# A change to a kernel

A Trainium2 kernel in raw Bass. Each change is traced through the code before it is run; then its result is given, and at the end why.

## The inputs

From the reference program:

~~~python
D_MODEL = 1024
BATCH = 1
SEQ = 256
DEPTH = 1
D_MIX = D_MODEL
HEAD_DIM = 64
MLSTM_HEADS = (D_MIX // 2) // HEAD_DIM
MOBA_HEADS = (D_MIX // 2) // HEAD_DIM
MLSTM_WIDTH = MLSTM_HEADS * HEAD_DIM
MOBA_WIDTH = MOBA_HEADS * HEAD_DIM
MLSTM_CHUNK = 128
CONV_WIDTH = 4
MOBA_BLOCK = 256
MOBA_TOPK = 3
MOBA_Q_CHUNK = 64
N_EXPERTS = 32
TOP_K = 4
D_FF = D_MODEL
SWIGLU_LIMIT = 7.0
SWIGLU_ALPHA = 1.702
PLE_DIM = 256
RMS_EPS = 1e-6
PROJ_COLS = 4 * MLSTM_WIDTH + 2 * MLSTM_HEADS + 3 * MOBA_WIDTH
kernel_name = "hymba_mlstm_moba_moe_block"
_drawn_inputs = setup_inputs
def setup_inputs(seed: int = 0) -> dict:
    key = jax.random.key(seed)
    ks = jax.random.split(key, 24)
    L = DEPTH
    def nrm(k, shape, scale):
        return jax.random.normal(k, shape, jnp.float32) * scale
    return {
        "x": nrm(ks[0], (BATCH, SEQ, D_MODEL), 1.0),
        "p": nrm(ks[1], (DEPTH, BATCH, SEQ, PLE_DIM), 1.0),
        "mix_norm_g": 1.0 + nrm(ks[2], (L, D_MODEL), 0.02),
        "w_in": nrm(ks[3], (L, D_MODEL, PROJ_COLS), D_MODEL ** -0.5),
        "conv_w": nrm(ks[4], (L, CONV_WIDTH, 2 * MLSTM_WIDTH), CONV_WIDTH ** -0.5),
        "conv_b": nrm(ks[5], (L, 2 * MLSTM_WIDTH), 0.02),
        "igate_b": nrm(ks[6], (L, MLSTM_HEADS), 0.1),
        "fgate_b": jnp.linspace(3.0, 6.0, MLSTM_HEADS, dtype=jnp.float32) + nrm(ks[7], (L, MLSTM_HEADS), 0.1),
        "mlstm_head_g": 1.0 + nrm(ks[8], (L, MLSTM_HEADS, HEAD_DIM), 0.02),
        "q_norm_g": 1.0 + nrm(ks[9], (L, HEAD_DIM), 0.02),
        "k_norm_g": 1.0 + nrm(ks[10], (L, HEAD_DIM), 0.02),
        "w_out": nrm(ks[11], (L, D_MIX, D_MODEL), D_MIX ** -0.5),
        "ffn_norm_g": 1.0 + nrm(ks[12], (L, D_MODEL), 0.02),
        "w_router": nrm(ks[13], (L, D_MODEL, N_EXPERTS), D_MODEL ** -0.5),
        "b_router": nrm(ks[14], (L, N_EXPERTS), 0.01),
        "w_gate_up": nrm(ks[15], (L, N_EXPERTS, D_MODEL, 2 * D_FF), D_MODEL ** -0.5),
        "b_gate_up": nrm(ks[16], (L, N_EXPERTS, 2 * D_FF), 0.02),
        "w_down": nrm(ks[17], (L, N_EXPERTS, D_FF, D_MODEL), D_FF ** -0.5),
        "b_down": nrm(ks[18], (L, N_EXPERTS, D_MODEL), 0.02),
        "ple_norm_g": 1.0 + nrm(ks[19], (L, D_MODEL), 0.02),
        "w_ple_gate": nrm(ks[20], (L, D_MODEL, D_MODEL), D_MODEL ** -0.5),
        "w_ple_proj": nrm(ks[21], (L, PLE_DIM, D_MODEL), PLE_DIM ** -0.5),
    }
def setup_inputs(seed=0):
    import zlib
    import numpy as np
    out = dict(_drawn_inputs(seed))
    spreads = {}
    factors = {'igate_b': 64.0,
     'q_norm_g': 4.822,
     'b_gate_up': 5.928,
     'b_down': 6.833,
     'ple_norm_g': 46.166}
    for name, (base, spread) in spreads.items():
        noise = np.random.default_rng([zlib.crc32(name.encode()), seed]).standard_normal(out[name].shape)
        drawn = base * np.exp(spread * noise) if base else spread * noise
        out[name] = __import__('jax').numpy.asarray(drawn.astype(out[name].dtype))
    for name, factor in factors.items():
        out[name] = (out[name] * factor).astype(out[name].dtype)
    return out
~~~

## The kernel

This version passes the check below. Parts that the changes do not touch are left out, as marked.

~~~python
from contextlib import ExitStack
import concourse.bass as bass
from concourse import mybir
F32 = mybir.dt.float32
I32 = mybir.dt.int32
U32 = mybir.dt.uint32
ALU = mybir.AluOpType
ACT = mybir.ActivationFunctionType
AX = mybir.AxisListType
P = 128
EPS = 1e-6
LIMIT = 7.0
# ... lines 13 to 15 left out
RING = 11
X_SLOT = 10
SLOTS = 64
def hybrid_layer(nc, x, p, mix_norm_g, w_in, conv_w, conv_b, igate_b, fgate_b, mlstm_head_g, q_norm_g,
                 k_norm_g, w_out, ffn_norm_g, w_router, b_router, w_gate_up, b_gate_up, w_down, b_down,
                 ple_norm_g, w_ple_gate, w_ple_proj, out):
    S, D = x.shape[1:]
    H, DH = mlstm_head_g.shape[1:]
    E = w_router.shape[2]
    PLE = p.shape[3]
    K = D // P
    TT = S // P
    W = H * DH
    CONV = conv_w.shape[1]
    PAIRS = E // 2
    NB = 512
# ... lines 32 to 35 left out
    CHUNK_QK, CHUNK_WO_B, CHUNK_WO_A = 3, 7, 8
# ... lines 37 to 41 left out
    MOE_SLOT = [3, 4, 5, 6, 0, 9, 1, 7, 2, 8, X_SLOT]
# ... lines 43 to 47 left out
    PER_PASS = PER_PAIR * PAIRS
# ... lines 49 to 57 left out
    ROUNDS = PAIRS
    assert S == 2 * P and D == 2 * NB and W == NB and 2 * DH == P and PLE == 2 * P and E == 32
    assert RING == len(MOE_SLOT) and X_SLOT == RING - 1
# ... lines 61 to 63 left out
    CHUNKS = [(pair,) + part for pair in range(PAIRS) for part in (LAST_STREAM if pair == PAIRS - 1 else STREAM)]
# ... lines 65 to 68 left out
    for n in range(POSITIONS + FINALS):
        if n < RING:
            SLOT_OF.append(MOE_SLOT[n])
        else:
            idle = {s: max(i for i in range(n) if SLOT_OF[i] == s) for s in MOE_SLOT
                    if s != X_SLOT and (n <= PLE_AT or s != SLOT_OF[PLE_AT])}
# ... lines 75 to 80 stand in the diff
        def sb(name, shape, dt=F32):
            return ctx.enter_context(nc.sbuf_tensor(name, shape, dt))
        def sem(name):
            return ctx.enter_context(nc.semaphore(name))
        hu = ctx.enter_context(nc.psum_tensor("hu", [P, 4, NB], F32))
        po = ctx.enter_context(nc.psum_tensor("po", [P, 2, NB], F32))
        aux = ctx.enter_context(nc.psum_tensor("aux", [P, 2, NB], F32))
# ... lines 88 to 92 left out
        g_perm = sb("g_perm", [P, K])
# ... lines 94 to 152 left out
        h2 = xs
# ... lines 154 to 157 left out
        before, ones = (early[:, 6 * TRI + 4 * S + i * P:6 * TRI + 4 * S + (i + 1) * P] for i in range(2))
        arow, mrow, negm, negmt, zrow = (early[0:H, 6 * TRI + i * S:6 * TRI + (i + 1) * S] for i in range(5))
        xg = num_xg[:, VX:VX + K * P].rearrange("p (k s) -> p k s", k=K)
        onehot = num_xg[:, NB:NB + S].rearrange("p (t e s) -> p t e s", t=TT, e=2)
# ... lines 162 to 168 left out
        xg0 = early[:, 2048:2048 + K * P].rearrange("p (k s) -> p k s", k=K)
# ... lines 170 to 194 left out
        ring_full = [sem(f"ring_full{i}") for i in range(RING)]
# ... lines 196 to 220 left out
        xs_ready = sem("xs_ready")
# ... lines 222 to 276 left out
        part_loaded = [sem(f"part_loaded{i}") for i in range(len(SPLIT))]
# ... lines 278 to 286 left out
        keep_ready = sem("keep_ready")
        onehot_ready = sem("onehot_ready")
        ghot_ready = sem("ghot_ready")
        ghotT_ps = sem("ghotT_ps")
# ... lines 291 to 296 stand in the diff
        gated_ready = sem("gated_ready")
        act_ready = sem("act_ready")
        actT_ps = sem("actT_ps")
        actT_ready = sem("actT_ready")
# ... lines 301 to 317 left out
        def wait_chunk(eng, n):
            eng.wait_ge(ring_full[PRE_SLOT[n]], 16 * PRE_SLOT[:n + 1].count(PRE_SLOT[n]))
        def wait_position(eng, ps, m):
            slot_m = SLOT_OF[m]
            in_pass = SLOT_OF[:POSITIONS].count(slot_m)
# ... lines 323 to 329 stand in the diff
            eng.wait_ge(half_loaded, ps * (16 * len(HALVED)) + 16 * (HALVED.index(m) + 1))
        def wait_part(eng, ps, pair, kind, e, part):
            eng.wait_ge(chunk_done, ps * PER_PASS + (MOE0 + CHUNKS.index((pair, kind, e, part)) + 1))
        def wait_released(eng, ps, m):
            if AT[m] is None:
                eng.wait_ge(ple_ready, ps * QUADS + QUADS)
            else:
                eng.wait_ge(chunk_done, ps * PER_PASS + (MOE0 + CHUNKS.index(AT[m]) + 1))
        def occupant(m):
            return max(i for i in range(min(m, POSITIONS)) if SLOT_OF[i] == SLOT_OF[m])
        def wait_final_chunk(eng, npass, c):
            slot_c = SLOT_OF[POSITIONS + c]
            in_pass = SLOT_OF[:POSITIONS].count(slot_c)
            eng.wait_ge(ring_full[slot_c], npass * (16 * in_pass) + 16 * (PRE_SLOT.count(slot_c) + 1))
# ... lines 344 to 349 left out
        def wait_job(eng, j):
            if last_of_chunk(j):
                eng.wait_ge(chunk_done, JOB_CHUNK[j] + 1)
            else:
                eng.wait_ge(job_ps, sum(not last_of_chunk(i) for i in range(j + 1)))
        def selections(pair):
            return pair + 1 + (pair >= NEXT_PAIR)
        def gathers(pair):
            return 2 + 2 * selections(pair - 1) if pair else 2
        QUAD_BANKS = [hu[:, 2, :], hu[:, 3, :], po[:, 0, :], po[:, 1, :]]
        def moe_slot(m):
            return arena[:, 0:4096] if SLOT_OF[m] == X_SLOT else ring[:, SLOT_OF[m], :]
# ... lines 362 to 364 left out
        LAST_BANKS = [aux[:, 0, :], aux[:, 1, :], hu[:, 1, :], po[:, 0, :]]
        FIN = [(0, 0, NB), (1, 0, NB), (2, 0, NB), (3, 0, NB // 2), (3, NB // 2, NB)]
        def fin_bank(q, lo, hi):
            return (po[:, 1, :] if lo else LAST_BANKS[q])[:, lo:hi]
        def out_bank(q, lo):
            return po[:, 0, :] if lo else hu[:, q, :]
# ... lines 371 to 376 left out
        def _(sp):
            sp.dma_start(xt[:, 0, :], x_src[:, 0, :]).then_inc(x_loaded[0], 16)
            def load(n, dst, src):
                if n >= 6:
                    sp.wait_ge(chunk_done, n - 6 + 1)
                sp.dma_start(dst, src).then_inc(ring_full[PRE_SLOT[n]], 16)
# ... lines 383 to 388 left out
            for n in range(1, len(SECTIONS)):
                load(n, slot(n, NB, K), w_in_k[:, :, SECTIONS[n]:SECTIONS[n] + NB])
                if n == 5:
                    sp.dma_start(pt_in[:], p_src).then_inc(late_loaded, 16)
                    sp.dma_start(g_head[:], mlstm_head_g[0].rearrange("h d -> (h d)")
                                 .rearrange("(o n) -> o n", o=1).to_broadcast([P, W])).then_inc(late_loaded, 16)
                    sp.dma_start(g_perm[:], ffn_norm_g[0].rearrange("(q k) -> q k", k=K)).then_inc(late_loaded, 16)
                    sp.dma_start(brb[:], b_router.to_broadcast([P, E])).then_inc(late_loaded, 16)
# ... lines 397 to 403 left out
            sp.dma_start(negbc.rearrange("p h s -> p (h s)"), negm_d.rearrange("h s -> (h s)").rearrange("(o n) -> o n", o=1)
                         .to_broadcast([P, H * S])).then_inc(negbc_loaded, 16)
            load(CHUNK_WO_A, slot(CHUNK_WO_A, D, 4), w_out_k[:, 0:4, :])
            def load_position(m):
                dst = moe_slot(m)
                full = ring_full[SLOT_OF[m]]
# ... lines 410 to 427 left out
            def load_second_half(m):
# ... lines 429 to 435 left out
                sp.dma_start(ring[:, SLOT_OF[m], rest:4 * D], src[:, rest:4 * D]).then_inc(ring_full[SLOT_OF[m]], 16)
            def load_columns(m, lo, hi, full):
                pair, kind, e, part = AT[m]
                expert = 2 * pair + e
                src = dn_src[expert, part, :, :] if kind else gu_src[expert, part, :, :]
                sp.dma_start(moe_slot(m)[:, lo:hi], src[:, lo:hi]).then_inc(full, 16)
            def refill(ps, m):
                if m == RING:
                    sp.wait_ge(half_done, ps * 3 + 1)
                    load_columns(m, 0, D, refill_quarter)
                    sp.wait_ge(half_done, ps * 3 + 2)
                elif m == RING + 1:
                    sp.wait_ge(half_done, ps * 3 + 3)
                    load_columns(m, 0, 2 * D, next_half)
                    wait_released(sp, ps, occupant(m))
                    load_columns(m, 2 * D, 4 * D, ring_full[SLOT_OF[m]])
# ... lines 452 to 457 left out
                if m in HALVED:
                    load_second_half(m)
            FREED = {3: 4, 4: 5, 5: 6, 6: 7, 0: 7, 1: 8}
            for m in range(RING):
# ... lines 462 to 467 stand in the diff
                    load_position(m)
                    sp.wait_ge(mscore_ps, H // 2)
                    load_columns(SPLIT[0], 2 * D, 4 * D, part_loaded[0])
                elif MOE_SLOT[m] == 7:
                    sp.wait_ge(hm_ready, 2)
                    load_position(m)
                    load_columns(SPLIT[1], 2 * D, 4 * D, part_loaded[1])
# ... lines 475 to 487 stand in the diff
            npass = sp.value_load(npass_i[0:1, 0:1], min_val=1, max_val=S // SLOTS)
            with sp.If(npass > 1):
                with sp.Fori(1, npass) as ps:
                    sp.wait_ge(y_done, ps * (QUADS * ROUNDS) + QUADS)
# ... lines 492 to 496 left out
                    for m in range(RING, POSITIONS):
                        if m == RING + X_SLOT:
                            wait_released(sp, ps, X_SLOT)
# ... lines 500 to 502 left out
            for c in range(2):
                wait_released(sp, npass - 1, occupant(POSITIONS + c))
                sp.dma_start(final_slot(c, D, 4), w_pg_k[:, 4 * c:4 * c + 4, :]).then_inc(ring_full[SLOT_OF[POSITIONS + c]], 16)
            for i, (q, lo, hi) in enumerate(FIN):
                sp.wait_ge(fin_step, 2 * i + 2)
                sp.dma_start(quad(out_dst, q)[:, lo:hi], quad(xs, q)[:, lo:hi]).then_inc(stored, 16)
            sp.wait_ge(stored, 16 * len(FIN))
        @block.gpsimd
        def _(pool):
# ... lines 512 to 549 left out
            def mask_decay(h):
                pool.wait_ge(dmat_ready, h + 1)
                d = decays[:, h % 4, :].rearrange("p (b s) -> p b s", b=3)[:, 0:3:2, :]
                g.tensor_tensor(d, d, tri[:].rearrange("p (o s) -> p o s", o=1).to_broadcast([P, 2, P]),
                                ALU.mult).then_inc(dmask_ready, 1)
# ... lines 555 to 559 left out
            def output_gain(tt):
                pool.wait_ge(og_ready, tt + 1)
                g.tensor_tensor(og[:, tt, :], og[:, tt, :], g_head[:], ALU.mult).then_inc(ogg_ready, 1)
# ... lines 563 to 581 left out
            g.tensor_tensor(w_r[:], w_r[:], cols[:, :, 9:10].to_broadcast([P, K, E]), ALU.mult).then_inc(wr_ready, 1)
        @block.tensor
        def _(pe):
            mm = nc.tensor.matmul
# ... lines 586 to 597 left out
            def job(j):
                n = JOB_CHUNK[j]
                bank = hu[:, j % 2, :]
# ... lines 601 to 615 left out
            def w_out_part(q, ks, lo=0, hi=NB):
                tt, b = divmod(q, HALVES)
                bank = out_bank(q, lo)
# ... lines 619 to 675 left out
            mm(aux[0:E + H, 0, 0:S], sel_part[:], gpart, start=True, stop=True).then_inc(gate_ps, 1)
# ... lines 677 to 686 left out
            pe.wait_ge(xs_ready, TT)
# ... lines 688 to 724 left out
            def moba_values(i):
# ... lines 726 to 730 left out
                bank = aux[:, 1, :] if i % 2 else hu[:, 3, :]
# ... lines 732 to 759 left out
            def mlstm_num(h):
# ... lines 761 to 768 left out
                bank = aux[:, h % 2, :]
                mm(bank[:, 0:n], s[:, 0:P], vx[:, 0, h, :], start=True, stop=True)
                mm(bank[:, n:2 * n], s[:, P:S], vx[:, 0, h, :], start=True, stop=False)
                mm(bank[:, n:2 * n], s[:, S:TRI], vx[:, 1, h, :], start=False, stop=True).then_inc(num_ps, 1)
            def output_transposes(grp, bank):
                pe.wait_ge(hm_ready, grp + 1)
                for j in range(2):
                    for tt in range(TT):
                        c = grp * S + j * P
                        last = tr(bank[:, j * S + tt * P:j * S + (tt + 1) * P], hm[:, tt, c:c + P], ident[:])
# ... lines 779 to 791 left out
            wait_chunk(pe, CHUNK_WO_B)
# ... lines 793 to 815 left out
            def quad_transposes(q, bank, js=range(4)):
                for j in js:
                    last = tr(bank[:, j * P:(j + 1) * P], quad(xt, q)[:, j * P:(j + 1) * P], ident[:])
                last.then_inc(xq_ps, 1)
            def logit_parts(tt, ks=range(K)):
                for k in ks:
                    c = 32 * (k % 4)
                    last = mm(aux[c:c + E, tt, 0:P], w_r[:, k, :], x2T[:, tt, k, :], start=(k < 4),
                              stop=(k >= 4), skip_group_check=True)
                return last
            def logits(tt):
                pe.wait_ge(lpart_ready, tt + 1)
                mm(aux[:, tt, P:P + E], lpart[:, tt * P:(tt + 1) * P], sel_part[:, 0:E], start=True, stop=True).then_inc(logit_ps, 1)
            def gather_part(tt, ks):
                for k in ks:
                    last = mm(hu[:, 2 + k // 4, (k % 4) * P:(k % 4 + 1) * P], h2[:, tt, k * P:(k + 1) * P],
                              onehot[:, tt, :, :].rearrange("p e s -> p (e s)"), start=(tt == 0 and k % 4 == 0), stop=(tt == 1),
                              skip_group_check=True)
                return last
            def counts_here():
                pe.wait_ge(mask_ready, 1)
                pe.wait_ge(count_consts, 3)
                pe.wait_ge(hmT_ready, 2)
                mm(po[:, 0, 0:E], before[:], mask[:, 0, :], start=True, stop=True).then_inc(pos_ps, 1)
# ... lines 840 to 866 left out
            mm(po[:, 1, 0:E], ones[:], mask[:, 0, :], start=True, stop=False, skip_group_check=True)
            pe.wait_ge(onehot_ready, 1)
            logits(1)
            pe.wait_ge(xs_ready, TT + 1)
            gather_part(0, range(0, 6))
            pe.wait_ge(mask_ready, 2)
            mm(po[:, 1, 0:E], before[:], mask[:, 1, :], start=False, stop=True, skip_group_check=True).then_inc(pos_ps, 1)
# ... lines 874 to 881 stand in the diff
                        last = mm(bank[:, (k % 4) * P:(k % 4 + 1) * P], h2[:, tt, k * P:(k + 1) * P],
                                  onehot[:, tt, :, :].rearrange("p e s -> p (e s)"), start=(tt == 0), stop=(tt == TT - 1))
                last.then_inc(xg_ps, 1)
            def scatter_expert(q, e, bank, more=False):
                tt, n = divmod(q, HALVES)
                r = slice(n * SLOTS, (n + 1) * SLOTS)
                return mm(bank, ghotT[r, e, tt * P:(tt + 1) * P], out_s[e][r, :], start=(e == 0), stop=(e == 1 and not more))
            def scatter(tt, biases):
                for e in range(2):
                    for n in range(HALVES):
                        last = scatter_expert(HALVES * tt + n, e, aux[:, n, :], biases)
                if biases:
                    for n in range(HALVES):
                        last = mm(aux[:, n, :], gatesT[:, tt * P:(tt + 1) * P], bias[64:64 + E, n * NB:(n + 1) * NB],
                                  start=False, stop=True)
                last.then_inc(scatter_ps, 1)
            def embedding_transposes():
                pe.wait_ge(late_loaded, LATE)
                for k in range(PLE // P):
                    for tt in range(TT):
                        last = tr(aux[:, 1, k * S + tt * P:k * S + tt * P + P], pt_in[:, tt, k * P:(k + 1) * P], ident[:])
                last.then_inc(pT_ps, 1)
            def ple(q):
                tt, n = divmod(q, HALVES)
                for k in range(PLE // P):
                    last = mm(aux[:, n, :], pT[:, k, tt * P:(tt + 1) * P], w_pp[:, k, n * NB:(n + 1) * NB],
                              start=(k == 0), stop=(k == PLE // P - 1))
                last.then_inc(ple_ps, 1)
            def expert_rows(part, expert):
                return sel_part[32 * part:32 * part + E, expert:expert + 1].to_broadcast([E, SLOTS])
            def up_bias(e, expert, first):
                for b in range(2):
                    for n in range(HALVES):
                        mm(hu[n * SLOTS:(n + 1) * SLOTS, 2 * e + b, :], expert_rows(b, expert),
                           bias[32 * b:32 * b + E, n * NB:(n + 1) * NB], start=first, stop=False, skip_group_check=True)
            def up_block(e, rows_of, w, k, first, halves=range(2)):
                for b in halves:
                    for n in range(HALVES):
                        o = k % 2 * 2 * D + b * D + n * NB
                        last = mm(hu[n * SLOTS:(n + 1) * SLOTS, 2 * e + b, :], rows_of[:, k, e * SLOTS:(e + 1) * SLOTS],
                                  w[:, o:o + NB], start=first, stop=(k == K - 1), skip_group_check=True)
# ... lines 923 to 927 left out
            def gate_rows():
                for tt in range(TT):
                    last = mm(aux[64:64 + E, 0, tt * P:(tt + 1) * P], gates[:, tt, :], ident[:], start=True, stop=True)
# ... lines 931 to 937 left out
            def down_rows(expert, h, w, bank, fs):
                for f in fs:
                    for n in range(HALVES):
                        o = f * D + n * NB
                        actT = gated(expert).rearrange("p (f s) -> p f s", s=P)
                        last = mm(bank[n * SLOTS:(n + 1) * SLOTS, :], actT[:, f, h * SLOTS:(h + 1) * SLOTS], w[:, o:o + NB],
# ... lines 944 to 947 left out
            with pe.Fori(0, npass) as ps:
                for pair in range(PAIRS):
                    pairs = ps * PAIRS
                    experts = ps * (2 * PAIRS)
                    def up_chunk(e, c):
                        m = position(pair, 0, e, c)
                        if m in HALVED:
                            wait_half(pe, ps, m)
                        wait_position(pe, ps, m)
                        if m == RING + 1:
                            pe.wait_ge(next_half, ps * 16 + 16)
                        w = moe_slot(m)
                        rows_of = xg if pair else xg0
                        first = c == 0 and (e == 1 or pair == 0)
                        if m == 0:
                            for b in range(2):
                                up_block(e, rows_of, w, 0, first, [b]).then_inc(half_done, 1)
                        else:
                            last = up_block(e, rows_of, w, 2 * c, first)
                        if m == 1:
                            last.then_inc(half_done, 1)
                        up_block(e, rows_of, w, 2 * c + 1, False).then_inc(chunk_done, 1)
                        if c == 2 and e == 0 and pair == 0:
                            up_bias(0, 0, False)
                    def down_chunk(e, h, bank):
                        m = position(pair, 1, e, h)
                        w = moe_slot(m)
                        if m in HALVED:
# ... lines 976 to 978 left out
                            down_rows(2 * pair + e, h, w, bank, range(0, 2))
                            rest = 2
                            if m == POSITIONS - 1:
                                rest = 3
                                pe.wait_ge(quarter_loaded, ps * 16 + 16)
                                down_rows(2 * pair + e, h, w, bank, range(2, rest))
                            wait_position(pe, ps, m)
                            last = down_rows(2 * pair + e, h, w, bank, range(rest, 4))
                        elif m in (POSITIONS - 4, POSITIONS - 3):
                            pe.wait_ge(early_half[m - (POSITIONS - 4)], ps * 16 + 16)
                            down_rows(2 * pair + e, h, w, bank, range(0, 2))
                            wait_position(pe, ps, m)
                            last = down_rows(2 * pair + e, h, w, bank, range(2, 4))
                        else:
                            wait_position(pe, ps, m)
                            last = down_rows(2 * pair + e, h, w, bank, range(4))
                        last.then_inc(chunk_done, 1)
                    def ple_quad(q):
# ... lines 997 to 1006 stand in the diff
                        pe.wait_ge(ghotT_ready, pairs + pair)
# ... lines 1008 to 1015 stand in the diff
                    if pair:
                        pe.wait_ge(ghot_ready, pairs + (pair + 1))
                        ghot_transposes()
                    up_chunk(0, 3)
                    up_chunk(1, 0)
# ... lines 1021 to 1028 left out
                    if pair < PAIRS - 1:
# ... lines 1030 to 1041 left out
                        if pair == NEXT_PAIR:
                            pe.wait_ge(onehot_ready, pairs + (selections(pair) + 1))
                            pe.wait_ge(y_done, ps * (QUADS * ROUNDS) + (pair * QUADS + QUADS))
                            for c in range(2):
                                gather_half(c, aux[:, c, :])
                        up_chunk(1, 1)
                        if pair == PLE_PAIR:
                            ple_quad(2)
                        up_chunk(1, 2)
                        if pair == PLE_PAIR:
                            ple_quad(3)
                        up_chunk(1, 3)
                        pe.wait_ge(onehot_ready, pairs + (selections(pair) + 2))
                        if pair == PLE_PAIR:
# ... lines 1056 to 1061 stand in the diff
                        for c in range(2):
                            gather_half(c, aux[:, c, :])
                        pe.wait_ge(act_ready, experts + (2 * pair + 2))
                        act_transposes(2 * pair + 1)
# ... lines 1066 to 1073 left out
                    else:
                        for c in range(1, 4):
                            up_chunk(1, c)
# ... lines 1077 to 1094 left out
                pe.wait_ge(out_s_ready, experts + 2 * PAIRS)
# ... lines 1096 to 1103 left out
            def gate_blocks(q, lo, hi, ks):
                tt, n = divmod(q, HALVES)
                for k in ks:
# ... lines 1107 to 1110 left out
                    last = mm(fin_bank(q, lo, hi), x3T[:, k, tt * P:(tt + 1) * P],
                              final_slot(k // 4, D, 4)[:, k % 4, n * NB + lo:n * NB + hi],
# ... lines 1113 to 1122 left out
            for q, lo, hi in FIN[HALVES:]:
                gate_blocks(q, lo, hi, range(K)).then_inc(fin_ps, 1)
        @block.vector
        def _(dve):
# ... lines 1127 to 1141 left out
            def scaled(tt):
# ... lines 1143 to 1145 left out
                v.tensor_tensor(hT[:, :, r], rawT[:, :, r],
                                hu[:, 3, r].rearrange("p (o t) -> p o t", o=1).to_broadcast([P, K, P]), ALU.mult)\
                 .then_inc(xs_ready, 1)
# ... lines 1149 to 1151 left out
            v.tensor_copy(gpart, aux[:, 1, 0:S]).then_inc(gpart_ready, 1)
            dve.wait_ge(gpart_ready, 1)
            v.tensor_tensor(gpart, gpart, hu[:, 3, 0:S], ALU.mult).then_inc(gpart_ready, 1)
# ... lines 1155 to 1158 left out
            def normed_half(i):
# ... lines 1160 to 1173 left out
                else:
                    v.tensor_tensor(out, q, inv, ALU.mult).then_inc(normed_ready, 1)
            def normed_transposed(i):
                dve.wait_ge(normT_ps, i + 1)
                j, tt = 4 * (i // 2), i % 2
                v.tensor_scalar(bqT[:, j:j + 4, tt * P:(tt + 1) * P],
                                aux[:, i % 2, :].rearrange("p (j t) -> p j t", j=4),
                                cols[:, 0, 7 + i // 2:8 + i // 2], DH ** -0.5 if i < 2 else 1.0,
                                ALU.mult, ALU.mult).then_inc(bqT_ready, 1)
# ... lines 1183 to 1211 left out
            def moba_max(h):
# ... lines 1213 to 1215 left out
                v.scalar_tensor_tensor(out=b, in0=dist[:], scalar=slope, in1=po[:, h % 2, 0:TRI],
                                       op0=ALU.mult, op1=ALU.add).then_inc(bias_ready, 1)
# ... lines 1218 to 1221 left out
            def normalised(h):
# ... lines 1223 to 1226 left out
                for tt, (lo, hi) in enumerate(((0, P), (P, TRI))):
                    v.tensor_scalar(smat[:, h % 2, lo:hi], smat[:, h % 2, lo:hi], inv[:, tt:tt + 1], None,
                                    ALU.mult).then_inc(pn_ready, 1)
            def convolved(h):
# ... lines 1231 to 1234 left out
                for back in range(1, CONV):
                    dve.wait_ge(conv_step, CONV * h + back)
                    v.scalar_tensor_tensor(out=qkT[:, h, back:S], in0=src[:, 0:S - back],
                                           scalar=cols[:, h, 5 - back:6 - back], in1=qkT[:, h, back:S],
                                           op0=ALU.mult, op1=ALU.add).then_inc(conv_step, 1)
# ... lines 1240 to 1249 left out
            def residual(q):
# ... lines 1251 to 1254 left out
                for lo, hi, added in ((0, NB // 2, half_added), (NB // 2, NB, y_done)):
                    if lo:
                        dve.wait_ge(chunk_done, CHUNK_WO_A + 1)
                    v.tensor_tensor(quad(xt, q)[:, lo:hi], quad(xt, q)[:, lo:hi], out_bank(q, lo)[:, lo:hi], ALU.add).then_inc(added, 1)
# ... lines 1259 to 1263 left out
            def mlstm_output(grp):
# ... lines 1265 to 1286 left out
                v.tensor_tensor(h3, h3, g3, ALU.mult).then_inc(hm_ready, 1)
# ... lines 1288 to 1293 left out
            def tile_sum(tt):
# ... lines 1295 to 1298 left out
                first = 38 if tt else c
                v.tensor_tensor(stat[:, 2 + tt:3 + tt], stat[:, first:first + 1], stat[:, c + 1:c + 2], ALU.add).then_inc(sum_ready, 1)
# ... lines 1301 to 1303 left out
            def route_tile(tt):
# ... lines 1305 to 1315 left out
                v.tensor_scalar(stat[:, 32 + tt:33 + tt], top[:, tt, 0:1], -1.0, None, ALU.mult).then_inc(negtop_ready, 1)
# ... lines 1317 to 1333 left out
            def weighted_scores(h):
# ... lines 1335 to 1338 left out
                v.scalar_tensor_tensor(out=smat[:, h % 2, :], in0=po[:, h % 2, 0:TRI], scalar=DH ** -0.5,
                                       in1=decays[:, h % 4, :], op0=ALU.mult, op1=ALU.mult).then_inc(smat_ready, 1)
# ... lines 1341 to 1368 left out
            def one_hot(first):
                v.tensor_tensor(onehot, iota_s[:].rearrange("p (a b s) -> p a b s", a=1, b=1).to_broadcast([P, TT, 2, SLOTS]),
                                posm[:, :, first].rearrange("p t (e o) -> p t e o", o=1).to_broadcast([P, TT, 2, SLOTS]),
# ... lines 1372 to 1374 left out
            routed(v.scalar_tensor_tensor(out=cnt[:, 4:4 + S // SLOTS], in0=thresholds[:], scalar=cnt[:, 0:1],
                                          in1=iota_s[:, 0:S // SLOTS], op0=ALU.is_lt, op1=ALU.mult))
            v.tensor_reduce(npass_i[:], cnt[0:1, 4:4 + S // SLOTS], AX.X, ALU.max).then_inc(npass_ready, 1)
            routed(v.tensor_scalar(posm[:, :, E:E + 2], posm[:, :, 0:2], -float(SLOTS), None, ALU.add), False)
            def gathered(count, banks, rows_of):
                for c in range(2):
                    dve.wait_ge(xg_ps, count + (c + 1))
# ... lines 1382 to 1388 stand in the diff
            routed(v.reciprocal(stat[:, 36:38], stat[:, 34:36]))
            for tt in range(TT):
# ... lines 1391 to 1396 stand in the diff
                    v.tensor_tensor(quad(xt, q), quad(xt, q), banks[q], ALU.add).then_inc(y_done, 1)
            dve.wait_ge(npass_ready, 1)
            npass = dve.value_load(npass_i[0:1, 0:1], min_val=1, max_val=S // SLOTS)
            with dve.Fori(0, npass) as ps:
                for pair in range(PAIRS):
                    pairs = ps * PAIRS
                    experts = ps * (2 * PAIRS)
                    def gated_selection():
                        for tt in range(TT):
                            for e in range(2):
                                n = 2 * pair + e
                                last = v.tensor_scalar(ghot[:, tt, e, :, :],
                                                       iota_s[:].rearrange("p (r s) -> p r s", r=1).to_broadcast([P, 2, SLOTS]),
                                                       posm[:, tt, n:n + 1], gates[:, tt, n:n + 1], ALU.is_equal, ALU.mult)
                        last.then_inc(ghot_ready, 1)
                    def activation(e):
# ... lines 1413 to 1421 left out
                        v.tensor_tensor(glu, glu, hu[:, 2 * e, :], ALU.mult).then_inc(gated_ready, 1)
                        dve.wait_ge(lin_ready, experts + (n + 1))
                        dve.wait_ge(gated_ready, experts + (n + 1))
                        v.scalar_tensor_tensor(out=glu, in0=lin, scalar=1.0, in1=glu,
                                               op0=ALU.add, op1=ALU.mult).then_inc(act_ready, 1)
                    if pair:
                        wait_part(dve, ps, pair - 1, 1, 1, 1)
                        dve.wait_ge(ghotT_ps, pairs + pair)
# ... lines 1430 to 1435 stand in the diff
                        one_hot(slice(first, first + 2))
                    if pair == 1:
                        dve.wait_ge(keep_ready, ps * 2 + 1)
                        for tt in range(TT):
                            dve.wait_ge(x_loaded[tt], ps * 16 + 16)
                            dve.wait_ge(scatter_ps, ps * (TT * ROUNDS) + (tt + 1))
                            for n in range(HALVES):
                                q = tt * HALVES + n
                                v.scalar_tensor_tensor(out=quad(xt, q), in0=quad(xt, q), scalar=keep, in1=aux[:, n, :],
                                                       op0=ALU.mult, op1=ALU.add).then_inc(base_done, 1)
                            for n in range(HALVES):
                                q = tt * HALVES + n
                                dve.wait_ge(base_done, ps * QUADS + (q + 1))
                                x2 = h2[:, tt, :].rearrange("p (k q) -> p q k", k=K)[:, n * NB // K:(n + 1) * NB // K, :]
                                xq = quad(xt, q).rearrange("p (q k) -> p q k", k=K)
                                v.scalar_tensor_tensor(out=xq, in0=x2, scalar=stat[:, 8 + TT + tt:9 + TT + tt], in1=xq,
                                                       op0=ALU.mult, op1=ALU.add).then_inc(y_done, 1)
                    elif pair:
                        for tt in range(TT):
                            dve.wait_ge(scatter_ps, ps * (TT * ROUNDS) + ((pair - 1) * TT + tt + 1))
                            add_y(tt, [aux[:, 0, :], aux[:, 1, :]] * TT)
                    if pair == BIAS_PAIR:
                        v.memset(bias[64:64 + E, :], 0.0).then_inc(bdn_cleared, 1)
                        dve.wait_ge(bdn_cleared, ps + 1)
# ... lines 1460 to 1466 stand in the diff
                        gathered(ps * (2 * PAIRS) + (gathers(pair + 1) - 2), aux, xg)
                    if pair == 0:
                        wait_part(dve, ps, 0, 1, 1, 0)
                        gated_selection()
                dve.wait_ge(ghot_ready, pairs + PAIRS)
                dve.wait_ge(onehot_ready, pairs + (PAIRS + 2))
# ... lines 1473 to 1476 left out
                for tt in range(TT):
                    dve.wait_ge(scatter_ps, ps * (TT * ROUNDS) + ((PAIRS - 1) * TT + tt + 1))
                    add_y(tt, LAST_BANKS)
                dve.wait_ge(y_done, ps * (QUADS * ROUNDS) + (QUADS * ROUNDS + QUADS))
            def quad_columns(q):
                dve.wait_ge(xq_ps, QUADS + q + 2)
                for j in range(4):
                    k = 4 * (q % HALVES) + j
                    v.tensor_scalar(x3T[:, k, q // HALVES * P:(q // HALVES + 1) * P], X3_BANKS[q][:, j * P:(j + 1) * P],
                                    cols[:, k, 1:2], None, ALU.mult).then_inc(hT_dve, 1)
# ... lines 1487 to 1493 left out
            for i, (q, lo, hi) in enumerate(FIN):
# ... lines 1495 to 1497 left out
                v.tensor_tensor(quad(xs, q)[:, lo:hi], quad(lin2, q)[:, lo:hi], quad(ple_s, q)[:, lo:hi], ALU.mult)\
                 .then_inc(fin_step, 1)
                dve.wait_ge(fin_step, 2 * i + 1)
                v.tensor_tensor(quad(xs, q)[:, lo:hi], quad(xs, q)[:, lo:hi], quad(xt, q)[:, lo:hi], ALU.add).then_inc(fin_step, 1)
        @block.scalar
        def _(act):
# ... lines 1504 to 1569 left out
            def moba_pair(i):
                act.wait_ge(bo_ps, i + 1)
                a.copy(mixT[:, 4 + i, :], (aux[:, 1, :] if i % 2 else hu[:, 3, :])[:, 0:S]).then_inc(bo_ready, 1)
            def probabilities_transposed(h):
# ... lines 1574 to 1576 left out
                a.copy(dmat[:, h % 2, :], (aux[:, 0, :] if h % 2 else hu[:, 2, :])[:, 0:TRI]).then_inc(pnT_ready, 1)
# ... lines 1578 to 1596 left out
            def numerator(h):
                act.wait_ge(num_ps, h + 1)
                a.copy(num[:, :, h, :], aux[:, h % 2, 0:2 * (DH + 1)].rearrange("p (t d) -> p t d", t=TT)).then_inc(num_ready, 1)
# ... lines 1600 to 1605 left out
            def output_tile(grp, bank):
                act.wait_ge(hmT_ps, grp + 1)
                a.copy(mixT[:, 2 * grp:2 * grp + 2, :].rearrange("p k s -> p (k s)"), bank).then_inc(hmT_ready, 1)
# ... lines 1609 to 1639 left out
            def logit_rows(tt):
                act.wait_ge(lpart_ps, tt + 1)
                a.copy(lpart[:, tt * P:(tt + 1) * P], aux[:, tt, 0:P]).then_inc(lpart_ready, 1)
            def tile_h2(tt):
                act.wait_ge(rstd_ready, TT + tt + 1)
                a.activation(h2[:, tt, :].rearrange("p (k q) -> p k q", k=K), xt[:, tt, :].rearrange("p (q k) -> p k q", k=K),
                             ACT.Copy, scale=stat[:, 16 + TT + tt:17 + TT + tt]).then_inc(xs_ready, 1)
# ... lines 1647 to 1681 left out
            with act.Fori(0, npass) as ps:
                for pair in range(PAIRS):
# ... lines 1684 to 1691 left out
                    def expert_out(e, bank):
                        wait_part(act, ps, pair, 1, e, 1)
                        a.copy(out_s[e], bank).then_inc(out_s_ready, 1)
                    def ple_quad(q):
                        act.wait_ge(ple_ps, ps * QUADS + (q + 1))
                        a.copy(quad(ple_s, q), aux[:, q % HALVES, :]).then_inc(ple_ready, 1)
# ... lines 1698 to 1704 left out
                    if pair == 0:
                        act.wait_ge(gatesT_ps, ps + 1)
                        a.copy(gatesT, aux[64:64 + E, 0, 0:S]).then_inc(gatesT_ready, 1)
                    if pair < PAIRS - 1:
                        if pair == PLE_PAIR:
                            act.wait_ge(pT_ps, ps + 1)
                            a.copy(pT.rearrange("p k s -> p (k s)"), aux[:, 1, :]).then_inc(pT_ready, 1)
# ... lines 1712 to 1767 left out
~~~

## The check

Each version is built for the chip and then run in the instruction-level simulator with its race detector on. The run must end, and the outputs must be finite and agree with the reference within bounds. A version can fail by a data race, a semaphore race, a deadlock, NaN or inf, wrong values, a read of memory that it has not written, or a refusal by the build. The simulator fills memory that was never written with NaN and refuses most reads of bytes that still belong to an earlier tile.

## Change 1, to the kernel above

~~~diff
--- before.py
+++ after.py
@@ -75,6 +75,7 @@
             SLOT_OF.append(min(idle, key=idle.get))
     X3_SLOT = SLOT_OF[POSITIONS - 6]
     SPLIT = [MOE_SLOT.index(8), MOE_SLOT.index(X_SLOT), MOE_SLOT.index(2)]
+    SPLIT_PARTS = [2, 2, 1]
     assert X3_SLOT not in (SLOT_OF[PLE_AT], *SLOT_OF[POSITIONS:])
     ctx = ExitStack()
     with ctx:
@@ -291,6 +292,8 @@
         ghotT_ready = sem("ghotT_ready")
         xg_ps = sem("xg_ps")
         xg_ready = sem("xg_ready")
+        lead_ready = sem("lead_ready")
+        rest_ps = sem("rest_ps")
         glu_ready = sem("glu_ready")
         lin_ready = sem("lin_ready")
         sig_ready = sem("sig_ready")
@@ -323,7 +326,7 @@
             loads = PRE_SLOT.count(slot_m) + SLOT_OF[:min(m + 1, POSITIONS)].count(slot_m)
             eng.wait_ge(ring_full[slot_m], ps * (16 * in_pass) + 16 * loads)
             if m in SPLIT:
-                eng.wait_ge(part_loaded[SPLIT.index(m)], 16)
+                eng.wait_ge(part_loaded[SPLIT.index(m)], 16 * SPLIT_PARTS[SPLIT.index(m)])
         def position(pair, kind, e, part):
             return AT.index((pair, kind, e, part))
         def wait_half(eng, ps, m):
@@ -462,6 +465,8 @@
                 if MOE_SLOT[m] in FREED:
                     sp.wait_ge(chunk_done, FREED[MOE_SLOT[m]])
                     load_position(m)
+                    if FREED[MOE_SLOT[m]] == CHUNK_WO_B + 1:
+                        load_columns(SPLIT[0], D, 2 * D, part_loaded[0])
                 elif MOE_SLOT[m] == CONST_SLOT:
                     sp.wait_ge(dmask_ready, H)
                     sp.wait_ge(ogg_ready, TT)
@@ -475,13 +480,15 @@
                 elif MOE_SLOT[m] == 2:
                     sp.wait_ge(wo_half, 1)
                     load_columns(m, 0, 2 * D, part_loaded[2])
+                    sp.wait_ge(xs_ready, TT + 1)
+                    load_columns(SPLIT[1], 0, D, part_loaded[1])
                     sp.wait_ge(chunk_done, MOE0)
                     load_columns(m, 2 * D, 4 * D, ring_full[2])
                 elif MOE_SLOT[m] == 8:
-                    load_columns(m, 0, 2 * D, ring_full[8])
+                    load_columns(m, 0, D, ring_full[8])
                 else:
                     sp.wait_ge(xs_ready, 2 * TT)
-                    load_columns(m, 0, 2 * D, ring_full[X_SLOT])
+                    load_columns(m, D, 2 * D, ring_full[X_SLOT])
             for m in range(RING, POSITIONS):
                 refill(0, m)
             sp.wait_ge(npass_ready, 1)
@@ -874,8 +881,8 @@
             gather_part(0, range(6, K))
             pe.wait_ge(onehot_ready, 2)
             pe.wait_ge(xs_ready, 2 * TT)
-            for c in range(2):
-                gather_part(1, range(4 * c, 4 * c + 4)).then_inc(xg_ps, 1)
+            gather_part(1, range(0, 2)).then_inc(xg_ps, 1)
+            gather_part(1, range(2, 4)).then_inc(xg_ps, 1)
             def gather_half(c, bank):
                 for k in range(4 * c, 4 * c + 4):
                     for tt in range(TT):
@@ -997,10 +1004,16 @@
                         if q >= HALVES:
                             pe.wait_ge(ple_ready, ps * QUADS + (q - HALVES + 1))
                         ple(q)
-                    pe.wait_ge(xg_ready, ps * (2 * PAIRS) + (gathers(pair) - 1))
                     if pair == 0:
+                        pe.wait_ge(lead_ready, ps + 1)
                         pe.wait_ge(y_done, ps * (QUADS * ROUNDS) + QUADS)
+                    else:
+                        pe.wait_ge(xg_ready, ps * (2 * PAIRS) + (gathers(pair) - 1))
                     up_chunk(0, 0)
+                    if pair == 0:
+                        gather_part(1, range(4, K)).then_inc(rest_ps, 1)
+                        pe.wait_ge(xg_ready, ps * (2 * PAIRS) + 1)
+                        up_chunk(0, 1)
                     pe.wait_ge(xg_ready, ps * (2 * PAIRS) + gathers(pair))
                     if pair:
                         pe.wait_ge(out_s_ready, experts + 2 * pair)
@@ -1008,8 +1021,7 @@
                         if pair == BIAS_PAIR:
                             pe.wait_ge(gatesT_ready, ps + 1)
                         scatter(0, pair == BIAS_PAIR)
-                    up_chunk(0, 1)
-                    if pair:
+                        up_chunk(0, 1)
                         pe.wait_ge(y_done, ps * (QUADS * ROUNDS) + (pair * QUADS + 2))
                         scatter(1, pair == BIAS_PAIR)
                     up_chunk(0, 2)
@@ -1056,6 +1068,7 @@
                             pe.wait_ge(ple_ready, ps * QUADS + QUADS)
                         elif pair == NEXT_PAIR:
                             pe.wait_ge(xg_ready, ps * (2 * PAIRS) + (gathers(pair) + 2))
+                            pe.wait_ge(lead_ready, ps + 2)
                         elif pair == 0:
                             pe.wait_ge(gatesT_ready, ps + 1)
                         pe.wait_ge(y_done, ps * (QUADS * ROUNDS) + (pair * QUADS + QUADS))
@@ -1382,7 +1395,13 @@
                     v.tensor_tensor(rows_of[:, 4 * c:4 * c + 4, :], banks[:, c, :].rearrange("p (k s) -> p k s", k=4),
                                     g_perm[:, 4 * c:4 * c + 4].rearrange("p (k o) -> p k o", o=1).to_broadcast([P, 4, P]),
                                     ALU.mult).then_inc(xg_ready, 1)
-            gathered(0, hu[:, 2:4, :], xg0)
+            def rows_copied(rows_of, bank, lo, hi, j):
+                return v.tensor_tensor(rows_of[:, lo:hi, :], bank[:, j * P:(j + hi - lo) * P].rearrange("p (k s) -> p k s", s=P),
+                                       g_perm[:, lo:hi].rearrange("p (k o) -> p k o", o=1).to_broadcast([P, hi - lo, P]), ALU.mult)
+            dve.wait_ge(xg_ps, 1)
+            rows_copied(xg0, hu[:, 2, :], 0, 2, 0).then_inc(lead_ready, 1)
+            dve.wait_ge(xg_ps, 2)
+            rows_copied(xg0, hu[:, 2, :], 2, 4, 2).then_inc(xg_ready, 1)
             dve.wait_ge(route_exp, TT)
             routed(v.tensor_tensor(gates[:], gates[:], mask[:], ALU.mult))
             routed(v.tensor_reduce(stat[:, 34:36], gates[:], AX.X, ALU.add))
@@ -1391,6 +1410,8 @@
                 v.tensor_scalar(gates[:, tt, :], gates[:, tt, :], stat[:, 36 + tt:37 + tt], None, ALU.mult)\
                  .then_inc(gates_ready, 1)
             dve.wait_ge(gates_ready, TT)
+            dve.wait_ge(rest_ps, 1)
+            rows_copied(xg0, hu[:, 3, :], 4, K, 0).then_inc(xg_ready, 1)
             def add_y(tt, banks):
                 for n in range(HALVES):
                     q = tt * HALVES + n
@@ -1430,6 +1451,8 @@
                         gated_selection()
                     else:
                         dve.wait_ge(chunk_done, ps * PER_PASS + MOE0)
+                    if pair == 0:
+                        dve.wait_ge(rest_ps, ps + 1)
                     if pair < PAIRS - 1:
                         dve.wait_ge(xg_ps, ps * (2 * PAIRS) + gathers(pair))
                         first = E if pair == NEXT_PAIR else 2 * pair + 2
@@ -1460,7 +1483,10 @@
                     dve.wait_ge(y_done, ps * (QUADS * ROUNDS) + (pair * QUADS + QUADS))
                     activation(0)
                     if pair == NEXT_PAIR:
-                        gathered(ps * (2 * PAIRS) + gathers(pair), aux, xg0)
+                        dve.wait_ge(xg_ps, ps * (2 * PAIRS) + (gathers(pair) + 2))
+                        rows_copied(xg0, aux[:, 1, :], 4, K, 0).then_inc(xg_ready, 1)
+                        rows_copied(xg0, aux[:, 0, :], 2, 4, 2).then_inc(xg_ready, 1)
+                        rows_copied(xg0, aux[:, 0, :], 0, 2, 0).then_inc(lead_ready, 1)
                         one_hot(slice(2 * pair + 2, 2 * pair + 4))
                     activation(1)
                     if pair < PAIRS - 1:
~~~

### Trace

1. Hunks in order.
 - `SPLIT_PARTS = [2, 2, 1]`: parts for SPLIT[0] (slot 8), SPLIT[1] (X_SLOT), SPLIT[2] (slot 2).
 - New semaphores `lead_ready`, `rest_ps`.
 - `wait_position`: `part_loaded[i]` threshold becomes 16 * parts.
 - SP: columns D..2D of SPLIT[0] go to `part_loaded[0]` once `chunk_done` reaches CHUNK_WO_B + 1 = 8.
 - SP: columns 0..D of SPLIT[1] go to `part_loaded[1]` after `xs_ready` >= TT+1; slot 8's own load shrinks to 0..D; the X_SLOT load becomes D..2D.
 - PE prologue: `gather_part(1, ...)` covers k 0..1 and 2..3, one `xg_ps` each.
 - PE loop: pair 0 waits `lead_ready`, runs up_chunk(0,0), gathers k 4..7 into hu bank 3 (`rest_ps`), waits `xg_ready`, then up_chunk(0,1); for later pairs up_chunk(0,1) moves inside `if pair`.
 - PE, NEXT_PAIR: extra wait `lead_ready` >= ps+2.
 - DVE: `gathered(0, ...)` becomes two copies; a third follows the gates; pair 0 waits `rest_ps`; NEXT_PAIR writes xg0 in three copies.

2. Column coverage. SPLIT[0], slot 8: 0..D on `ring_full[8]`, D..2D and 2D..4D on `part_loaded[0]`, total 32 = 16*2. SPLIT[1], X_SLOT: 0..D and 2D..4D on `part_loaded[1]`, D..2D on `ring_full`. SPLIT[2]: 0..2D on `part_loaded[2]`, 2D..4D on `ring_full[2]`. All four quarters are covered. `wait_position` waits the full sums, so the skill's warning about two DMAs sharing one semaphore does not bite: no intermediate value is waited on in the printed lines.

3. Where does the new SPLIT[0] load stand? MOE_SLOT = [3,4,5,6,0,9,1,7,2,8,10]; FREED values are 4,5,6,7,7,8, so the value 8 belongs only to slot 1 (m=6). It runs once, after `chunk_done` >= 8. Slot 8 held CHUNK_WO_A, chunk index 8. PRE_SLOT is left out, but the layout `slot(CHUNK_WO_A, D, 4)` is 4*D columns, K-rows 0..3, hence columns D..2D are k=1. Is chunk 8 still being read when chunk 7 is finished? `load(CHUNK_WO_A, slot(CHUNK_WO_A, D, 4), ...)` fills all of it if it lies in slot 8.

4. Which slot does CHUNK_WO_A use? FREED says slot 1 is freed at 8, so chunk 7 (WO_B) sits in slot 1. Slots 3..6 free at 4..7, slot 0 at 7. Slot 2's first half waits `wo_half`, and its second half waits `chunk_done` >= MOE0. That identifies slot 2 as WO_A: its halves free at `wo_half` and at `chunk_done` MOE0 = 9. Slot 7 waits `hm_ready`, slot 9 is CONST_SLOT. Slot 8 then holds something else: in the old code its 0..2D load has no fresh wait of its own beyond SP order, after slot 2's wait of `chunk_done` >= MOE0, while 2D..4D was loaded after the `mscore_ps` wait.

5. What occupied slot 8's columns D..2D? The old load came after `wo_half`, `chunk_done` >= 9. SP order for m: 3,4,5,6,0,9,1,7,2,8,X. Now D..2D is loaded at m=6, after `mscore_ps` >= H/2 at m=5, `dmask_ready`, `ogg_ready`, and `chunk_done` 8. The allocation lines 88 to 152 that alias slot 8 are left out. The author split 2D..4D at `mscore_ps`; the quarter D..2D goes after WO_B. What the lower half holds is not printed. Candidates are the MoBA probability, mixT or hm tiles. `chunk_done` 8 is PE finishing `wait_chunk(pe, CHUNK_WO_B)` work, late in the prologue. Deciding lines are left out; no fault is shown.

6. SPLIT[1], X_SLOT = `arena[:, 0:4096]`, columns 0..D. Old wait: `xs_ready` >= 2*TT, meaning both h2 tiles written and hence xt read. The arena's lower half held what? `xs_ready` TT+1 = 3 is `tile_h2(0)` done. hT/xs-like tiles in arena columns 0..1023 would have to be dead by then. `tile_h2(1)` reads `xt[:, 1, :]`. The old gate at 2*TT suggests `x2T` or similar in the arena. If x2T[:, 0] occupies 0..D (K*P = 1024 columns = D), then its last reader is `logit_parts(0)`, before which PE precedes... `tile_h2(0)` waits `rstd_ready`; ordering is on unseen lines. The size match with one tile of 1024 columns is consistent with x2T laid out [P, TT, K, P]: tile 0 in 0..D, tile 1 in D..2D. Left out, so not settled.

7. SP deadlock question: the wait `xs_ready` >= 3 now stands before `chunk_done` >= MOE0. The increment comes from ACT `tile_h2(0)`, which waits `rstd_ready` from routing, after the residual. PE in turn requires ring loads only from up_chunk on, in the loop. Nothing before needs slot 2's second half. Closed.

8. PE loop, pair 0, ps = 0. `lead_ready` >= 1 follows `xg_ps` >= 1. up_chunk(0,0) uses k 0 and 1: rows written by the first copy. It writes hu banks 0 and 1. `gather_part(1, range(4,K))` writes hu bank 2 + 1 = 3, columns 0..511, start false: `start=(tt == 0 and ...)`, so it accumulates on tile 0's part in bank 3. Nothing has restarted bank 3 since: up_chunk(0,*) touches banks 0 and 1. up_bias(0) likewise. The copy of k 2..3 reads bank 2 columns 256..511 while PE writes banks 0, 1 or 3: no collision.

9. Does the first lead copy collide with PE's second gather? It starts at `xg_ps` 1, reads hu bank 2, and PE then issues `gather_part(1, range(2, 4))` into the same hu bank 2, columns 256..511. Old code: half 0 in bank 2, half 1 in bank 3, so the copy of c=0 read bank 2 while PE wrote bank 3. New: `mm(hu[:, 2 + k // 4, ...])` for k=2,3 gives 2 + 0 = bank 2. DVE waits only `xg_ps` >= 1, and PE waits nothing between its two gathers. Both touch bank 2 in all four quadrants. The skill's PSUM page says TensorE writing and VectorE reading one bank × quadrant at once raises PSUM_COLLISION, disjoint columns included; guarding must be by bank.

10. Could anything order them? The four matmuls of the second gather (tt=1, k=2,3: two matmuls) are issued directly after the first pair on PE. DVE's copy needs only the increment at k=1's completion. PE never waits on `lead_ready` until the loop, after the second gather. DVE's `xg_ps` 2 wait follows the lead copy. So no edge joins copy and gather. The two gather lines are adjacent in the hunk.

11. Is the conflict surely reported? The bytes are disjoint (columns 0..255 against 256..511). The check counts a bank conflict among data races, so the unordered pair suffices, provided its detector works by ordering at bank level; if only by timing, the time of the two matmuls and the DVE semaphore wake and start may be comparable.

12. Counts elsewhere. xg_ready in pair 0: k 2..3 copy gives 1, k 4..7 gives 2. PE waits 1 before chunk 1 (k 2,3), then gathers(0) = 2. Matching. DVE's third copy waits `rest_ps` 1, placed after gates: PE reaches the gather after up_chunk(0,0), which waits `y_done` >= QUADS.

13. Where do those `y_done` increments come from? `residual(q)` adds y_done in the prologue for four quads, so QUADS is already met. SP also waits that form. The add_y definition is after, unused before the loop. up_chunk(0,0) needs its slot 3 load, independent. No cycle.

14. NEXT_PAIR: `xg_ps` +2, copies of aux bank 1 (k 4..7), aux bank 0 (2..3, 0..1): two `xg_ready`, one `lead_ready`, so `lead_ready` ends at ps+2 at pass ps. Pass 1 pair 0 waits ps+1 = 2, met. But the loop for ps=1, pair 0 runs `gather_part(1, range(4, K))` again: it uses onehot and h2 of that time and writes hu bank 3 without start, an unused result. DVE pair 0 waits `rest_ps` ps+1 before rewriting onehot. `xg_ready` then: pass 1 wants 2*PAIRS+2, per pass additions are 2*PAIRS. Balanced. up_chunk(1,0) restarts banks 2 and 3 with first true, so bank 3's leftovers vanish.

15. Weighing: counts and weight coverage close; early loads into slot 8 and the arena rest on lines left out. The met fault is DVE's lead copy reading hu bank 2 while PE writes `gather_part(1, range(2, 4))` into it, unordered on every schedule. The expected first failure is a PSUM bank conflict reported as a data race.

Verdict before the run: it fails with a data race (chance of passing: 23 in 100).

### Result

The version failed with a data race.

~~~text
PsumBankConflict: PSUM bank conflict (core 0): DVE READ(hu) and the earlier PE WRITE(hu) both use PSUM bank 2, partitions 0-31, and nothing orders them: the earlier instruction is PE instruction #399 and engine DVE is only synchronized with PE instructions through #397.
Prior Instruction I-1966 :  PE Matmult out=[dt.float32@hu_set+1408:[[2048, 128], [1, 128]]] in=[dt.float32@num_xg_set+640:[[2064, 128], [1, 128]], dt.float32@big1_set+1408:[[2048, 128], [1, 128]]] start_tensor_calc=False stop_tensor_calc=True tile_size=(128, 128) tile_position=(0, 0)  update:S[xg_ps]++1
Current Instruction I-5474 : DVE TensorTensor wait:S[xg_ps]>=1 out=[dt.float32@arena_set+4096:[[5632, 128], [1, 256]]] in=[dt.float32@hu_set+1024:[[2048, 128], [1, 256]], dt.float32@g_perm_set:[[8, 128], [1, 2], [0, 128]]] op=AluOpType.mult  update:S[lead_ready]++1
~~~

## Trying a fix

Step 9 found it. DVE's lead copy waits `xg_ps` >= 1 and reads bank 2 (I-5474), while PE's I-1966, the matmul that raises `xg_ps` at the end of `gather_part(1, range(2, 4))`, still writes there. PE #399 lies beyond #397, the last instruction ordered.

~~~diff
--- before.py
+++ after.py
@@ -1399,7 +1399,6 @@
                 return v.tensor_tensor(rows_of[:, lo:hi, :], bank[:, j * P:(j + hi - lo) * P].rearrange("p (k s) -> p k s", s=P),
                                        g_perm[:, lo:hi].rearrange("p (k o) -> p k o", o=1).to_broadcast([P, hi - lo, P]), ALU.mult)
-            dve.wait_ge(xg_ps, 1)
+            dve.wait_ge(xg_ps, 2)
             rows_copied(xg0, hu[:, 2, :], 0, 2, 0).then_inc(lead_ready, 1)
-            dve.wait_ge(xg_ps, 2)
             rows_copied(xg0, hu[:, 2, :], 2, 4, 2).then_inc(xg_ready, 1)
             dve.wait_ge(route_exp, TT)
~~~

A count of 2 covers every prologue write of bank 2. PE's next gather uses bank 3 and `up_chunk(0, 0)` uses banks 0 and 1, so both copies are clear. PE raises both counts without waiting for `lead_ready`, so no cycle arises, and no total changes. At NEXT_PAIR the copies already wait for both gathers. The remaining risk is a hidden fault in the early loads of slot 8 and the arena, whose earlier users are left out. Chance of passing: 80 in 100.

The patched version passed the check.

The pass confirms that holding the lead copy until `xg_ps` reaches 2 cures the fault in the simulator; the patched version was not run on a chip. The wait adds no more order than the shared bank needs. It gives up the overlap of the k 0..1 copy with the second gather, while `lead_ready` still releases `up_chunk(0, 0)` before the k 2..3 copy. The early loads that the forecast doubted stay in and pass.

## Why change 1 failed

The deciding rule is on the Trainium skill's PSUM page: TensorE writing and VectorE reading one bank × quadrant together raises `PSUM_COLLISION` and can spoil the read, even at disjoint columns. Before the change, the first signal followed all of k 0..3, and the next gather wrote another bank. A chip run of the failing version would be harmed whenever the two overlap in time (not run).

The trace in hindsight. The verdict before the run was right. Step 9 decided it, with step 10 showing that no wait intervenes.

Step 10 is false in "The four matmuls of the second gather": tt = 1 with k = 2 and 3 gives two, as its own parenthesis says.

Step 3's "Slot 8 held CHUNK_WO_A" has no printed support, and step 4 withdrew it. Step 4's own placement of WO_A in slot 2 is an inference.

The result settles step 11's doubt: the message objects to missing ordering at bank level.

Steps 5 and 6 left the early loads into slot 8 and the arena open on left-out lines. The patched version keeps those loads, so the check accepts them. Steps 7 and 13 also leaned on unprinted call order. Step 7's "PE in turn requires ring loads only from up_chunk on" is false as written: the prologue's `wait_chunk(pe, CHUNK_WO_B)` waits on `ring_full` too. That wait is for an earlier pre-loop load, so the step's conclusion does not depend on it.

To carry over. When a PSUM handoff is split into smaller signalled pieces, compute the bank of each piece: a reader released by the first signal must not share a bank and quadrant with matmuls issued after it, even at disjoint columns, unless a wait orders the reader and those matmuls.
